# A change to a kernel

A Trainium2 kernel in raw Bass. Each change is traced through the code before it is run; then its result is given, and at the end why.

## The inputs

From the reference program:

~~~python
D_MODEL = 1024
BATCH = 1
SEQ = 512
DEPTH = 2
ROPE_THETA = 10000.0
NORM_EPS = 1e-6
BRANCH_W = D_MODEL // 2
N_BRANCH = 3
GLA_HEADS = 4
GLA_DV = BRANCH_W // GLA_HEADS
GLA_DK = GLA_DV // 2
GLA_RANK = 16
GLA_TAU = 16.0
GLA_CHUNK = 64
GLA_QK_W = GLA_HEADS * GLA_DK
DIFF_HEADS = 4
DIFF_D = BRANCH_W // (2 * DIFF_HEADS)
DIFF_QK_W = DIFF_HEADS * 2 * DIFF_D
DIFF_QBLOCK = 128
DIL_HEADS = 8
DIL_HD = BRANCH_W // DIL_HEADS
DIL_W = DIL_HEADS * DIL_HD
DIL_PATTERNS = ((128, 1), (512, 4), (2048, 16))
DIL_QBLOCK = 64
IN_SPLITS = (
    GLA_QK_W, GLA_QK_W, BRANCH_W, BRANCH_W, GLA_RANK, GLA_RANK,
    DIFF_QK_W, DIFF_QK_W, BRANCH_W, BRANCH_W,
    DIL_W, DIL_W, BRANCH_W, BRANCH_W,
    N_BRANCH * D_MODEL,
)
IN_COLS = sum(IN_SPLITS)
kernel_name = "hybrid_gla_diff_dilated_encoder"
_drawn_inputs = setup_inputs
def setup_inputs(seed: int = 0) -> dict:
    key = jax.random.key(seed)
    ks = jax.random.split(key, 12)
    nrm = jax.random.normal
    return {
        "x": nrm(ks[0], (BATCH, SEQ, D_MODEL), jnp.float32),
        "norm_g": 1.0 + 0.02 * nrm(ks[1], (DEPTH, D_MODEL), jnp.float32),
        "w_in": nrm(ks[2], (DEPTH, D_MODEL, IN_COLS), jnp.float32) * D_MODEL ** -0.5,
        "gla_gate_up": nrm(ks[3], (DEPTH, 2, GLA_RANK, GLA_QK_W), jnp.float32) * GLA_RANK ** -0.5,
        "gla_gate_b": 0.02 * nrm(ks[4], (DEPTH, 2, GLA_QK_W), jnp.float32),
        "gla_norm_g": 1.0 + 0.02 * nrm(ks[5], (DEPTH, GLA_DV), jnp.float32),
        "diff_lambda": 0.1 * nrm(ks[6], (DEPTH, 4, DIFF_D), jnp.float32),
        "diff_norm_g": 1.0 + 0.02 * nrm(ks[7], (DEPTH, 2 * DIFF_D), jnp.float32),
        "w_branch": nrm(ks[8], (DEPTH, N_BRANCH, BRANCH_W, D_MODEL), jnp.float32) * BRANCH_W ** -0.5,
        "w_out": nrm(ks[9], (DEPTH, D_MODEL, D_MODEL), jnp.float32) * D_MODEL ** -0.5,
        "final_norm_g": 1.0 + 0.02 * nrm(ks[10], (D_MODEL,), jnp.float32),
    }
def setup_inputs(seed=0):
    import zlib
    import numpy as np
    out = dict(_drawn_inputs(seed))
    spreads = {}
    factors = {'gla_gate_b': 8.0, 'gla_norm_g': 6.054, 'diff_norm_g': 8.0, 'final_norm_g': 2.918}
    for name, (base, spread) in spreads.items():
        noise = np.random.default_rng([zlib.crc32(name.encode()), seed]).standard_normal(out[name].shape)
        drawn = base * np.exp(spread * noise) if base else spread * noise
        out[name] = __import__('jax').numpy.asarray(drawn.astype(out[name].dtype))
    for name, factor in factors.items():
        out[name] = (out[name] * factor).astype(out[name].dtype)
    return out
~~~

## The kernel

This version passes the check below. Parts that the changes do not touch are left out, as marked.

~~~python
import math
from contextlib import ExitStack
import numpy as np
import concourse.bass as bass
from concourse import mybir
F32 = mybir.dt.float32
F32R = mybir.dt.float32r
U32 = mybir.dt.uint32
ACT = mybir.ActivationFunctionType
ALU = mybir.AluOpType
AX_X = mybir.AxisListType.X
P = 128
DEPTH, S, D = 2, 512, 1024
KT = D // P
QB = S // P
NG = 4
# ... lines 17 to 20 left out
HD = 64
# ... lines 22 to 35 left out
assert sum(LOADS_LAYER) == ROWS_LAYER
SLOT = [1, 2, 0, 3, 0, 1, 2, 3, 0, 1, 2, 3, 0, 1, 2, 0, 3]
VALUES = ["bv", "cv", "av"]
assert len(SLOT) == GU and (GU - 3) % RAW == 2
SPLIT = 4
OUT_SLOT = [3, 1, 2, 0]
# ... lines 42 to 50 stand in the diff
C_GA, C_GD, C_LI, C_DL, NPAR = 0, 1, 2, 4, 260
class Signal:
    def __init__(self, sem, per, credit=0):
        self.sem, self.per, self.credit = sem, per, credit
    def at(self, n, k):
        return self.sem, n * self.per + (self.credit + k)
class Chain:
    def __init__(self, eng, steps, n):
        self.eng, self.steps, self.n, self.k = eng, steps, n, 0
    def did(self, ins):
        ins.then_inc(self.steps.sem, 1)
        self.k += 1
        return self.k
    def need(self, k):
        self.eng.wait_ge(*self.steps.at(self.n, k))
    def last(self):
        self.need(self.k)
# ... lines 68 to 82 left out
def q_of(n, head):
    return 6 * n + head
def high_of(n, head):
# ... lines 86 to 93 stand in the diff
    with ExitStack() as ctx:
        def sb(name, shape, dt=F32):
            return ctx.enter_context(nc.sbuf_tensor(name, shape, dt))
        def bank(name):
            return ctx.enter_context(nc.psum_tensor(name, [P, S], F32))
        def sig(name, per, credit=0):
            return Signal(ctx.enter_context(nc.semaphore(name)), per, credit)
        par = sb("par", [P, C_DL])
        up = sb("up", [P, P + 1])
        sc = sb("sc", [P, 8])
# ... lines 104 to 106 left out
        sums = sb("sums", [P, 16])
        rs = sb("rs", [P, 16])
# ... lines 109 to 114 left out
        ident = sb("ident", [P, P])
        mean = sb("mean", [P, P], F32R)
        big = sb("big", [P, KT, S])
        x, wt = big, big[:, 4:8, :]
        raw, rot = big[:, 0:2, :], big[:, 2:4, :]
        raw_b, rot_b = big[:, 4:6, :], big[:, 6:8, :]
        wt1 = big[:, 0:4, :]
# ... lines 122 to 127 left out
        with nc.sbuf_tensor("group", [P, 3 * NG, S], F32) as group:
            pass
        yl = sb("yl", [P, 3 * NG, S], F32R)
        v = group[:, 0:3, :].rearrange("p a s -> p (a s)").rearrange("p (b c) -> p b c", b=QB)
        sg = group[:, 3:6, :]
# ... lines 133 to 144 left out
        yh = sb("yh", [P, 3 * NG, S], F32R)
        six = sb("six", [P, 6, S])
        probs, sneg = six[:, 0:4, :], six[:, 4:6, :]
        gates = six[:, :, :].rearrange("p (n g) s -> p n g s", n=2)
        w = sb("w", [P, 2, S])
        za = w
        gstage = sb("gstage", [P, 2, S])
# ... lines 152 to 159 stand in the diff
        obank, mbank = bank("obank"), bank("mbank")
        zbanks = score + turn + [obank, mbank]
# ... lines 162 to 173 left out
        gate_done = sig("gate_done", 1)
        glaatt_done = sig("glaatt_done", 1)
# ... lines 176 to 182 stand in the diff
        xr_done = sig("xr_done", 1)
        rx_ready = sig("rx_ready", 1)
# ... lines 185 to 193 left out
        qk_high = sig("qk_high", 4)
        copied = [sig(f"copied{n}", 4 * 16) for n in range(2)]
# ... lines 196 to 203 stand in the diff
        act_grp = sig("act_grp", 4)
        dve_free = sig("dve_free", len(BY_DVE) * NG)
# ... lines 206 to 218 left out
        b_rotated = sig("b_rotated", 1)
        b_parts = sig("b_parts", 1)
# ... lines 221 to 233 stand in the diff
        mixed = sig("mixed", 8, 2)
        dve_mix = sig("dve_mix", 24)
# ... lines 236 to 243 left out
        c_parts = sig("c_parts", 1)
        pool_grp = sig("pool_grp", 3)
# ... lines 246 to 252 stand in the diff
        x_back = sig("x_back", 16)
        gloaded = [sig(f"gloaded{s}", 4 * 16) for s in range(2)]
        s_out = sig("s_out", 16)
        block = ctx.enter_context(nc.Block())
        def free_of(name, L, i):
            if name in BY_DVE:
                return dve_free.at(L, len(BY_DVE) * i + (BY_DVE.index(name) + 1))
# ... lines 260 to 268 left out
        def ul(k):
            return yh[:, KT + k, :] if k < 4 else yl[:, (3, 4, 5, 9)[k - 4], :]
        def gain_of(n, k):
            return gain[:, n * KT + k:n * KT + k + 1]
        def rows_of(head):
            return slice(HD * head, HD * head + HD)
        def low_parts(eng, t, n, head):
            own, other = rows_of(head), rows_of(1 - head)
# ... lines 277 to 299 stand in the diff
        def _(sp):
            for n in range(4):
                t = slice(2 * n, 2 * n + 2)
                sp.dma_start(x[:, t, :], x_d[:, t, :]).then_inc(s_x[n].sem, 16)
            def unit(L, row, slot):
                sp.dma_start(raw_w[:, slot, :, :], w_d[L * ROWS_LAYER + row, :, :].rearrange(
# ... lines 306 to 323 stand in the diff
                sp.wait_ge(*gstored[0].at(L * NG, 0))
                sp.dma_start(gstage[:, 0, 0:4 * HD], par_d[L, :, C_DL:NPAR]).then_inc(s_par.sem, 16)
                for n in range(RAW if L == 0 else 0, RAW + 1):
                    sp.wait_ge(*split_done.at(L, n + 1 - RAW))
                    unit(L, n, arrival(n)[0])
                if L:
                    sp.wait_ge(*x_ready.at(L, 0))
                    sp.dma_start(xkeep_d, x[:, :, :]).then_inc(x_kept.sem, 16)
                with sp.Fori(0, NG) as i:
                    sp.wait_ge(*soft_ready.at(L * NG + i, 0))
                    sp.dma_start(up[:, :], up_d[L * NG + i, :, :]).then_inc(s_up.sem, 16)
                    for j in range(GU):
# ... lines 336 to 346 stand in the diff
                    if row == BRANCH_ROW + 8:
                        sp.wait_ge(*tile_done.at(L, BRANCH_TILE + 1))
                        if L:
                            sp.wait_ge(*x_kept.at(0, 16))
                        sp.dma_start(x[:, :, :], xkeep_d if L else x_d).then_inc(x_back.sem, 16)
            for h, cols in enumerate(halves):
                for k, n in ((3, 2), (0, 2), (5, 2), (7, 1), (2, 1)):
                    if k >= 3:
                        sp.wait_ge(*out_ready.at(h, k + n - 3))
                    else:
                        sp.wait_ge(*out_pool.at(h, k + n))
                    sp.dma_start(out_d[:, k:k + n, cols], y[:, k:k + n, cols]).then_inc(s_out.sem, 16)
            sp.wait_ge(*s_out.at(0, 16 * 10))
        @block.gpsimd
        def _(pool):
            pool.sem_inc(split_done.sem, RAW)
            def split_high(L, i, n, slot, free):
# ... lines 364 to 368 left out
                pool.tensor_scalar(wh[:, slot, :, :], src, 1.0, 1.0, ALU.mult, ALU.mult).then_inc(pool_high.sem, 1)
            def split_low(L, i, n, slot):
# ... lines 371 to 373 left out
                for k in range(0, KT, KT // 2):
                    half = slice(k, k + KT // 2)
                    ins = pool.tensor_tensor(wl[:, slot, half, :], src[:, half, :], wh[:, slot, half, :].bitcast(F32), ALU.subtract)
# ... lines 377 to 380 left out
            for L in range(DEPTH):
# ... lines 382 to 384 left out
                pool.tensor_scalar(wh[:, OUT_SLOT[0], :, :], raw_w[:, arrival(0)[0], :, :], 1.0, 1.0, ALU.mult, ALU.mult).then_inc(pool_high.sem, 1)
# ... lines 386 to 399 left out
                def tiles(i):
                    G = L * NG + i
                    grp = Chain(pool, pool_grp, G)
                    for u in range(4, GU):
                        if u == 3 + UNIT_TILES.index("m1"):
# ... lines 405 to 410 left out
                            pool.tensor_tensor(raw[:, :, :], raw[:, :, :], rot[:, :, :], ALU.add).then_inc(c_rotated.sem, 1)
# ... lines 412 to 431 left out
                for c in range(12):
                    if c == BRANCH_SLOTS:
                        pool.wait_ge(*ab_normed.at((L + 1) * NG, 0))
                        apart(pool)
                        for k in range(2 * NG):
                            pool.tensor_scalar(yh[:, k, :], y[:, k, :], 1.0, 1.0, ALU.mult, ALU.mult).then_inc(yh_ab.sem, 1)
# ... lines 438 to 442 left out
            for h, cols in enumerate(halves):
                for k in range(3):
                    pool.wait_ge(*rx_ready.at(DEPTH + h, 1))
                    pool.wait_ge(*xg_done.at(0, k + 1))
                    apart(pool)
                    pool.tensor_tensor(y[:, k, cols], x[:, k, cols], rx[:, cols], ALU.mult).then_inc(out_pool.sem, 1)
# ... lines 449 to 455 stand in the diff
            act.dma_start(gain[:, :], gain_d).then_inc(s_gain.sem, 16)
            for n in range(RAW):
# ... lines 458 to 460 left out
            def high_unscaled(n, e):
                act.wait_ge(*x_ready.at(n - 1, e + 1))
                act.activation(uh(e), x[:, e, :], ACT.Copy, scale=gain_of(n, e)).then_inc(uh_ready.sem, 1)
# ... lines 464 to 468 left out
            def rsqrt_of_x(n):
                act.wait_ge(*(xsum_done.at(n - 1, 1) if n else xpart_done.at(0, KT)))
                act.activation(rx, mbank[:, :], ACT.Ln, bias=cst[:, 0:1], scale=P / D).then_inc(act_pre.sem, 1)
                act.wait_ge(*act_pre.at(n, 1))
                act.activation(mbank[:, :], rx, ACT.Exp, scale=-0.5).then_inc(xr_done.sem, 1)
                act.activation(rx, rx, ACT.Exp, scale=-0.5).then_inc(rx_ready.sem, 1)
# ... lines 475 to 483 left out
            for L in range(DEPTH):
                rsqrt_of_x(L)
                def high_scaled(*tiles):
                    for k in tiles:
                        act.wait_ge(*t_ready.at(L, k + 1))
                        act.activation(hh[:, k, :], tbanks[k % 3][:, :], ACT.Copy).then_inc(hh_ready.sem, 1)
# ... lines 490 to 495 left out
                def group(i, first):
# ... lines 497 to 559 left out
                    def high_parts(n):
                        act.wait_ge(*(b_rotated, c_rotated)[n].at(G, 1))
                        t = (w, raw)[n]
                        for head in range(2):
                            own = rows_of(head)
                            act.activation(yh[own, q_of(n, head):high_of(n, head) + 1:2, :], t[own, 0:2, :], ACT.Copy).then_inc(qk_high.sem, 1)
                    def copy_rows(n, tile, head, src):
                        other = rows_of(1 - src)
                        act.dma_start(yh[other, tile(n, head), :].bitcast(F32), yh[rows_of(src), tile(n, head), :].bitcast(F32)).then_inc(copied[n].sem, 16)
# ... lines 569 to 592 left out
                    act.activation(kend[:, :, :], turn[0][:, :].rearrange("p (b c) -> p b c", b=QB), ACT.Copy).then_inc(kend_ready.sem, 1)
                    swap_halves("ck")
                    copy_low(0)
                    def tanh_gate(k, name):
                        have(name)
                        act.activation(sg[:, k, :], proj[T[name] % 2][:, :], ACT.Tanh, scale=0.5).then_inc(tanh_done.sem, 1)
                    def merge_gate(m):
                        have(f"m{m}")
                        act.wait_ge(*gstored[m % 2].at(G, 16 * (m // 2)))
                        free(act.activation(gstage[:, m % 2, :], proj[T[f"m{m}"] % 2][:, :], ACT.Tanh, scale=0.5))
                        act.wait_ge(*free_of(f"m{m}", L, i))
                        act.dma_start(gate_d[i * 6 + m, :, :], gstage[:, m % 2, :]).then_inc(gstored[m % 2].sem, 16)
# ... lines 605 to 624 stand in the diff
                    exp(0)
                    exp(1)
# ... lines 627 to 672 stand in the diff
                with act.Fori(1, NG) as i:
                    group(i, False)
                act.wait_ge(*y_read.at((L + 1) * NG, 0))
                load_gates(0)
                load_gates(1)
                for k in range(2 * NG, 3 * NG):
                    act.activation(yh[:, k, :], y[:, k, :], ACT.Copy).then_inc(yh_c.sem, 1)
# ... lines 680 to 684 left out
                for e in range(KT if L + 1 < DEPTH else KT - 1):
# ... lines 686 to 688 left out
                    elif e < 3:
                        act.wait_ge(*xsq_done.at(DEPTH, e + 1))
                        act.activation(x[:, e, :], x[:, e, :], ACT.Copy, scale=gain_of(DEPTH, e)).then_inc(xg_done.sem, 1)
            act.wait_ge(*xacc_done.at(DEPTH, KT - 6))
            for h, cols in enumerate(halves):
# ... lines 694 to 696 left out
                act.activation(rcol[:, 2 * h:2 * h + 2], last_mean[h][:, 0:2], ACT.Sqrt, bias=cst[:, 0:1], scale=P / D).then_inc(std_done.sem, 1)
                act.wait_ge(*spread.at(h, 2))
                act.activation(rx[:, cols], last_r_copied[h][:, cols], ACT.Copy).then_inc(rx_ready.sem, 1)
        @block.vector
        def _(dve):
            dve.sem_inc(y_read.sem, 1)
            dve.sem_inc(z_read.sem, 6)
            dve.sem_inc(x_ready.sem, 8)
            dve.sem_inc(mixed.sem, 2)
# ... lines 706 to 714 left out
            def add_square(n, e):
# ... lines 716 to 718 left out
                dve.tensor_tensor(six[:, 0, :], six[:, 0, :], six[:, sq_slot(e), :], ALU.add).then_inc(xacc_done.sem, 1)
            def low_unscaled(n, e):
                dve.wait_ge(*uh_ready.at(n, e + 1))
                dve.scalar_tensor_tensor(ul(e), x[:, e, :], gain_of(n, e), uh(e).bitcast(F32), ALU.mult, ALU.subtract).then_inc(ul_ready.sem, 1)
# ... lines 723 to 726 left out
            for L in range(DEPTH):
# ... lines 728 to 742 left out
                dve.tensor_tensor(turn[1][rows, :], turn[1][rows, :], rx[rows, :], ALU.mult).then_inc(low_scaled.sem, 1)
                dve.wait_ge(*low_scaled.at(L, 1))
                dve.tensor_copy(low[rows, :], turn[1][rows, :]).then_inc(low_rounded.sem, 1)
                dve.wait_ge(*low_rounded.at(L, 1))
                dve.tensor_tensor(low[more, :], turn[1][rows, :], low[rows, :].bitcast(F32), ALU.subtract).then_inc(low_ready.sem, 1)
# ... lines 748 to 757 left out
                def lambda_scales():
# ... lines 759 to 763 left out
                    chain.did(dve.tensor_scalar(sc[:, 4:5], par[:, C_GD:C_GD + 1], par[:, C_LI + 1:C_LI + 2], 0.5, ALU.mult, ALU.mult))
                    chain.last()
                    chain.close()
                    apart(dve)
                def group(i, first):
                    G = L * NG + i
# ... lines 770 to 776 stand in the diff
                        return ins.then_inc(dve_free.sem, 1)
                    dve.wait_ge(*gate_done.at(G, 1))
                    dve.tensor_scalar(rest, turn[0][:, :], up[:, P:P + 1], 0.0, ALU.add, ALU.min).then_inc(min_done.sem, 1)
                    dve.wait_ge(*soft_ready.at(G, 1))
                    grp.did(dve.tensor_tensor(rest, rest, qhat, ALU.subtract))
# ... lines 782 to 796 left out
                    for t, m in ((qhat, 0), (cum, 1), (rest, 1)):
                        ins = dve.tensor_tensor(t, raw[:, m, :], t, ALU.mult)
# ... lines 799 to 805 left out
                    dve.tensor_tensor(w[:, :, :], raw_b[:, :, :], rot_b[:, :, :], ALU.add).then_inc(b_rotated.sem, 1)
                    for head in range(2):
                        dve.wait_ge(*qk_high.at(G, head + 1))
# ... lines 809 to 822 left out
                    dve.tensor_tensor(attsum[:, :], att[:, 0, :], att[:, 1, :], ALU.add).then_inc(att_ready.sem, 1)
                    def row_max(j):
                        dve.wait_ge(*score_done.at(G, j + 1))
                        if j < 8:
                            dve.tensor_reduce(negmax[:, j:j + 1], score[j % 2][:, :], AX_X, ALU.max, negate=True).then_inc(max_ready.sem, 1)
                        else:
                            b = j % 4
# ... lines 830 to 836 stand in the diff
                    silu(1, "bg")
                    dve.wait_ge(*upd_done.at(G, 1))
                    f, b = slice(0, DK), slice(DK, P)
                    def update(n):
                        return (mbank if n % 2 else turn[1])[:, (n // 2) * DV:(n // 2 + 1) * DV]
                    for n in range(NC - 1):
# ... lines 843 to 845 left out
                        dve.scalar_tensor_tensor(state[f, n + 1, :], state[f, n, :], decay[f, n:n + 1], update(n)[f, :], ALU.mult, ALU.add)
                        ins = dve.scalar_tensor_tensor(state[b, r - 1, :], state[b, r, :], decay[b, r:r + 1], update(r)[b, :], ALU.mult, ALU.add)
# ... lines 848 to 872 stand in the diff
                            dve.wait_ge(*exp_done.at(G, c + 1))
                            grp.did(dve.reciprocal(rs[:, a:a + 2], sums[:, a:a + 2]))
                            grp.last()
                            dve.tensor_scalar(rs[:, c:c + 1], rs[:, c:c + 1], sc[:, 2:3], None, ALU.mult).then_inc(rs_ready.sem, 1)
                        else:
                            j = u + 4
                            dve.wait_ge(*exp_done.at(G, j + 1))
# ... lines 880 to 900 stand in the diff
                            dve.tensor_tensor(sq_low, mbank[:, :], sq_high.bitcast(F32), ALU.subtract).then_inc(sq_low_done.sem, 1)
# ... lines 902 to 940 stand in the diff
                with dve.Fori(1, NG) as i:
                    group(i, False)
                for k in range(3 * NG):
                    dve.wait_ge(*high_of_y(L, k))
                    dve.tensor_tensor(yl[:, k, :], y[:, k, :], yh[:, k, :].bitcast(F32), ALU.subtract).then_inc(yl_ready.sem, 1)
                mix = Chain(dve, dve_mix, L)
                for d in range(KT):
                    dve.wait_ge(*gloaded[d % 2].at(L, 16 * (d // 2 + 1)))
                    for g in range(3):
# ... lines 950 to 956 left out
                        dve.scalar_tensor_tensor(dst, gates[:, d % 2, g, :], 1.0, zbanks[zt % 6][:, :], ALU.add, ALU.mult).then_inc(z_read.sem, 1)
# ... lines 958 to 967 left out
                for e in range(KT if L + 1 < DEPTH else KT - 1):
                    dve.wait_ge(*tile_done.at(L, OUT_TILE + e + 1))
                    dve.scalar_tensor_tensor(x[:, e, :], proj[e % 2][:, :], 0.5, x[:, e, :], ALU.mult, ALU.add).then_inc(x_ready.sem, 1)
# ... lines 971 to 977 left out
            def last_update(h):
                dve.wait_ge(*tile_done.at(DEPTH - 1, OUT_TILE + KT + h))
                dve.scalar_tensor_tensor(x[:, KT - 1, halves[h]], last_out[h][:, halves[h]], 0.5, x[:, KT - 1, halves[h]],
                                         ALU.mult, ALU.add).then_inc(x_ready.sem, 1)
            def last_inverse(h):
                dve.wait_ge(*std_done.at(h, 1))
                dve.reciprocal(rcol[:, 2 * h:2 * h + 2], rcol[:, 2 * h:2 * h + 2]).then_inc(inv_done.sem, 1)
# ... lines 985 to 998 left out
        def _(pe):
# ... lines 1000 to 1018 left out
            for L in range(DEPTH):
# ... lines 1020 to 1026 left out
                def first_values():
                    def part(b, k, x_part, w_part, start, stop):
# ... lines 1029 to 1060 left out
                def group(i, first):
# ... lines 1062 to 1078 left out
                    def fill(steps):
                        nonlocal filled
                        while steps:
                            tile, k = divmod(filled, KT)
                            n = min(steps, KT - k)
                            project(FILLERS[tile], range(k, k + n))
                            filled, steps = filled + n, steps - n
# ... lines 1086 to 1131 left out
                    def scores(p):
                        if p == 0:
                            pe.wait_ge(*copied[0].at(G, 64))
                            pe.wait_ge(*att_ready.at(G, 1))
                        elif p < 5:
                            pe.wait_ge(*exp_done.at(G, 2 * p))
                        else:
                            pe.wait_ge(*max_ready.at(G, 2 * p))
                        if p == 4:
                            pe.wait_ge(*copied[1].at(G, 64))
# ... lines 1142 to 1159 stand in the diff
                                last = pe.matmul(dst, v[:, k, cols], weights[k], start=(k == 0), stop=(k == QB - 1))
                        last.then_inc(out_done.sem, 1)
                    def mean_of(dst, n):
                        pe.wait_ge(*sq_low_done.at(G, n))
                        pe.matmul(dst[:, :], mean[:, :], sq_high, start=True, stop=False)
                        pe.matmul(dst[:, :], mean[:, :], sq_low, start=False, stop=True).then_inc(out_done.sem, 1)
# ... lines 1166 to 1168 left out
                    fill(5)
                    pe.wait_ge(*state_ready.at(G, 1))
                    for b in range(QB):
                        t = slice(P * b, P * b + P)
                        pe.matmul(obank[:, t], v[:, b, 0:DV], attsum[:, t], start=(b == 0), stop=False, skip_group_check=True)
                        for n in (2 * b, 2 * b + 1):
# ... lines 1175 to 1212 stand in the diff
                with pe.Fori(0, 2) as half:
                    for c in range(6):
                        pe.wait_ge(*split_done.at(L, half * 6 + (BRANCH_ROW + c + 1)))
                        for is_low in range(2):
                            for zt in (2 * c, 2 * c + 1):
                                if not is_low:
                                    pe.wait_ge(*z_read.at(L, half * 12 + (zt - 5)))
# ... lines 1220 to 1277 left out
def tables():
    half = HD // 2
    inv = (1.0 / THETA ** (np.arange(0, HD, 2, dtype=np.float32) / HD)).astype(np.float32)
    ang = np.arange(S, dtype=np.float32)[:, None] * inv[None, :]
    lane = np.arange(P) % half
# ... lines 1283 to 1289 stand in the diff
    logs = np.where(count > 0, np.log(np.maximum(count, 1)), -1e30).astype(np.float32)
    t = np.arange(S) % CH
    cmask = np.ones((P, S), np.float32)
    cmask[:DK, t == 0] = 0
    cmask[DK:, t == CH - 1] = 0
    a, b = np.arange(P)[:, None], np.arange(P)[None, :]
# ... lines 1296 to 1305 left out
    at = columns()
# ... lines 1307 to 1324 left out
    for half in range(2):
# ... lines 1326 to 1350 left out
def kernel(x, norm_g, w_in, gla_gate_up, gla_gate_b, gla_norm_g, diff_lambda, diff_norm_g, w_branch, w_out, final_norm_g):
# ... lines 1352 to 1354 left out
        np.asarray(a) for a in (x, norm_g, w_in, gla_gate_up, gla_gate_b, gla_norm_g, diff_lambda, diff_norm_g, w_branch,
                                w_out, final_norm_g))
    cos, sin, lmask, cmask, gmask, ident = tables()
    arrays = {
        "x_t": np.ascontiguousarray(x.reshape(S, KT, P).transpose(2, 1, 0)),
        "weights": stream(w_in, w_branch, w_out),
        "params": parameters(gla_norm_g, diff_lambda, diff_norm_g),
        "decay_w": decay_projections(gla_gate_up, gla_gate_b),
# ... lines 1363 to 1374 stand in the diff
~~~

## The check

Each version is built for the chip and then run in the instruction-level simulator with its race detector on. The run must end, and the outputs must be finite and agree with the reference within bounds. A version can fail by a data race, a semaphore race, a deadlock, NaN or inf, wrong values, a read of memory that it has not written, or a refusal by the build. The simulator fills memory that was never written with NaN and refuses most reads of bytes that still belong to an earlier tile. The race detector takes semaphore waits and drains, with what follows from them, as order. Queue order serves between TensorE's matmuls and transposes, except in the row-tile case below; on another engine it does not order a compute instruction's write after an earlier compute instruction's read, whatever the distance. It also counts as data races, when nothing orders them, two engines on one PSUM bank and 32-partition quadrant, reads included; two matmuls from different row tiles of one tiling mode into one bank and quadrant; and two Pool instructions in which different Q7 cores both read or both write the same 16 partitions, the cores being counted from each operand's start partition. A wait on an engine's compute instruction covers its earlier compute instructions. Most reads of SBUF or PSUM bytes last written under another tensor's name are refused, padding included.

## Change 1, to the kernel above

~~~diff
--- before.py
+++ after.py
@@ -42,9 +42,10 @@
 BRANCH_SLOTS = 3
 LAYER_TILES = 1 + NG * NT + 24 + 8
 BRANCH_TILE, OUT_TILE = 1 + NG * NT, 1 + NG * NT + 24
-VIA = list(range(4,8))
-BY_PE = [u for u in range(12) if u not in VIA]
-PAIRS = len(VIA) // 2
+UNITS = 12
+PAIRS = UNITS // 2
+PAIR_BUFFERS = 3
+ROWS_AHEAD = 2 * P + 1
 FILLERS = ["cg", "m0", "m1", "m2", "m3", "m4", "m5"]
 BY_DVE = ["ag", "bg", "cg"]
 BY_ACT = [n for n in TILES if n not in BY_DVE]
@@ -86,8 +87,11 @@
     return 6 * n + 2 + head
 def low_of(n, head):
     return 6 * n + 4 + head
-def steps_of_weights():
-    return sum(2 if u in VIA else 3 for u in range(4)) + sum(1 for u in range(4, 12) if u not in VIA)
+def query_block(t, b):
+    first = 2 * P * (b // 2) + b % 2
+    return t[:, first:first + 2 * P - 1:2]
+def rows_past(b):
+    return 2 * P * (b // 2) + b % 2
 def unit_of(j):
     return j // 2 if j < 8 else j - 4
 def build(nc, x_d, w_d, par_d, up_d, gain_d, cos_d, sin_d, lmask_d, cmask_d, gmask_d, ident_d, out_d, gate_d, xkeep_d, turned_d):
@@ -152,8 +156,9 @@
         cos = sb("cos", [P, S])
         sin = sb("sin", [P, S])
         cmask = sb("cmask", [P, S])
-        lmask = sb("lmask", [P, 2 * S - P])
+        lmask = sb("lmask", [P, S + ROWS_AHEAD])
         gmask = sb("gmask", [P, 2, P], U32)
+        pair_spare = sb("pair_spare", [P, 2, 2, S])
         proj = [bank("proj0"), bank("proj1")]
         score = [bank("score0"), bank("score1")]
         turn = [bank("turn0"), bank("turn1")]
@@ -176,7 +181,6 @@
         kturn_done = sig("kturn_done", 1)
         upd_done = sig("upd_done", 1)
         score_done = sig("score_done", 16)
-        turn_done = sig("turn_done", len(BY_PE))
         out_done = sig("out_done", 5)
         act_free = sig("act_free", len(BY_ACT) * NG, 2)
         xsq_done = sig("xsq_done", KT)
@@ -196,8 +200,7 @@
         tanh_done = sig("tanh_done", 3)
         kend_ready = sig("kend_ready", 1)
         exp_done = sig("exp_done", 16)
-        wt_ready = sig("wt_ready", len(BY_PE), 1)
-        scaled = sig("scaled", len(VIA))
+        scaled = sig("scaled", UNITS)
         sq_done = sig("sq_done", 2)
         sq_high_done = sig("sq_high_done", 2)
         r_done = sig("r_done", 1)
@@ -221,13 +224,12 @@
         att_ready = sig("att_ready", 1)
         state_ready = sig("state_ready", 1)
         max_ready = sig("max_ready", 16)
-        w_ready = sig("w_ready", len(BY_PE))
-        rs_ready = sig("rs_ready", len(VIA))
-        turned_32 = sig("turned_32", len(VIA))
+        rs_ready = sig("rs_ready", UNITS)
+        turned_32 = sig("turned_32", UNITS)
         y_read = sig("y_read", 3, 1)
         sq_low_done = sig("sq_low_done", 2)
         s_mean = sig("s_mean", 0)
-        dve_grp = sig("dve_grp", 15 + steps_of_weights())
+        dve_grp = sig("dve_grp", 23)
         ab_normed = sig("ab_normed", 1)
         yl_ready = sig("yl_ready", 3 * NG)
         z_read = sig("z_read", 24, 6)
@@ -246,7 +248,8 @@
         out_pool = sig("out_pool", 3)
         pool_high = sig("pool_high", ROWS_LAYER)
         sent = [sig(f"sent{m}", 16) for m in range(PAIRS)]
-        back = sig("back", PAIRS * 64)
+        back_b = sig("back_b", 2 * 64)
+        back_c = sig("back_c", 4 * 64)
         swapped = sig("swapped", 2 * 64)
         gstored = [sig(f"gstored{s}", 3 * 16, 16) for s in range(2)]
         x_kept = sig("x_kept", 16)
@@ -277,23 +280,15 @@
             return eng.tensor_tensor(yh[other, q_of(n, head):low_of(n, head) + 1:4, :], t[own, 0:2, :],
                                      yh[own, q_of(n, head):high_of(n, head) + 1:2, :].bitcast(F32), ALU.subtract)
         def by_quarter(t, n):
-            return t.rearrange("p n s -> p (n s)").rearrange("p (c k n j) -> p k c n j", c=4, k=QB, n=2)[:, :, :, n, :]
-        def paired(t):
-            return t.rearrange("p k s -> p (k s)").rearrange("p (m k e) -> p m k e", m=2, k=QB)
+            return t.rearrange("p n s -> p (n s)").rearrange("p (c k j n) -> p k c j n", c=4, k=QB, n=2)[:, :, :, :, n]
+        def by_pair(t):
+            return t.rearrange("p k s -> p (k s)").rearrange("p (m a e) -> p m a e", m=2, a=4)
+        def keys_of(t, k):
+            return t.rearrange("p k s -> p (k s)").rearrange("p (a k e) -> p a k e", a=8, k=QB)[:, :, k, :]
+        def in_eighths(t):
+            return t.rearrange("p (a e) -> p a e", a=8)
         def pair_buffer(m):
-            return group[:, 8:10, :] if m == 1 else w
-        def by_token(t, b):
-            pair = t[:, 2 * P * (b // 2):2 * P * (b // 2) + 2 * P]
-            return pair.rearrange("p (a n j) -> p a n j", a=4, n=2)[:, :, b % 2, :]
-        def tokens(t, b):
-            return t[:, P * b:P * b + P].rearrange("p (a j) -> p a j", a=4)
-        def weights_used(G, u):
-            return turned_32.at(G, VIA.index(u) + 1) if u in VIA else w_ready.at(G, BY_PE.index(u) + 1)
-        def w_free(G, u):
-            if u in VIA:
-                m = VIA.index(u) // 2
-                return sent[m - 2].at(G, 16) if m >= 2 else turn_done.at(G, len([n for n in BY_PE if n < u]))
-            return turn_done.at(G, BY_PE.index(u - 2) + 1)
+            return (w, pair_spare[:, 0, :, :], pair_spare[:, 1, :, :])[m % PAIR_BUFFERS]
         def apart(eng):
             eng.sem_inc(s_passed.sem, 1)
         @block.sync
@@ -306,18 +301,19 @@
                     "p (t c) -> p t c", c=P)).then_inc(loaded[slot].sem, 16)
             def send(G, m):
                 sp.wait_ge(*turned_32.at(G, 2 * m + 2))
-                sp.dma_start(turned_d[m, :, :, :].rearrange("x p j -> p x j"), pair_buffer(m)[:, :, :].rearrange("p n s -> p (n s)").rearrange(
-                    "p (x j) -> p x j", j=64)).then_inc(sent[m].sem, 16)
+                sp.dma_start(turned_d[m, :, :], pair_buffer(m)[:, :, :].rearrange("p n s -> p (n s)")).then_inc(sent[m].sem, 16)
             def bring(G, m):
-                u = VIA[2 * m]
-                if u == 4:
+                if m == 2:
                     sp.wait_ge(*c_parts.at(G, 1))
                     apart(sp)
+                if m == 4:
+                    sp.wait_ge(*out_done.at(G, 3))
+                    apart(sp)
                 sp.wait_ge(*sent[m].at(G, 16))
-                weights = paired(wt1 if u < 8 else wt)
+                weights = by_pair(wt1 if m in (2, 3) else wt)
                 for c in range(4):
-                    sp.dma_start(weights[32 * c:32 * c + 32, u % 4 // 2, :, :].rearrange("i k (a j) -> i (k a) j", j=64),
-                                 turned_d[m, QB * c:QB * c + QB, :, :].rearrange("x (a i) j -> i (x a) j", i=32)).then_inc(back.sem, 16)
+                    sp.dma_start(weights[32 * c:32 * c + 32, m % 2, :, :],
+                                 turned_d[m, :, :].rearrange("(a i) (c e) -> i c a e", a=4, c=4)[:, c, :, :]).then_inc((back_b if m < 2 else back_c).sem, 16)
             for L in range(DEPTH):
                 sp.wait_ge(*y_read.at(L * NG, 0))
                 sp.dma_start(par[:, :], par_d[L, :, 0:C_DL]).then_inc(s_par.sem, 16)
@@ -336,11 +332,20 @@
                         last = 4 + j - RAW if j >= RAW else 4 + max(n for n in range(GU) if n % RAW == j) - GU
                         sp.wait_ge(*split_done.at(L, i * GU + (last + 1)))
                         unit(L, i * GU + (4 + j), arrival(4 + j)[0])
+                        if j == 14:
+                            send(L * NG + i, 0)
                         if j == 15:
-                            send(L * NG + i, 0)
+                            bring(L * NG + i, 0)
                     send(L * NG + i, 1)
-                    bring(L * NG + i, 0)
                     bring(L * NG + i, 1)
+                    send(L * NG + i, 2)
+                    bring(L * NG + i, 2)
+                    send(L * NG + i, 3)
+                    bring(L * NG + i, 3)
+                    send(L * NG + i, 4)
+                    bring(L * NG + i, 4)
+                    send(L * NG + i, 5)
+                    bring(L * NG + i, 5)
                 for row in range(BRANCH_ROW + RAW, ROWS_LAYER):
                     sp.wait_ge(*split_done.at(L, row - RAW + 1))
                     unit(L, row, arrival(row)[0])
@@ -449,7 +454,6 @@
         @block.scalar
         def _(act):
             act.sem_inc(act_free.sem, 2)
-            act.sem_inc(wt_ready.sem, 1)
             act.sem_inc(soft_ready.sem, 1)
             for s in range(2):
                 act.sem_inc(gstored[s].sem, 16)
@@ -605,20 +609,13 @@
                     def exp(j):
                         act.wait_ge(*max_ready.at(G, j + 1))
                         if j >= 4:
-                            act.wait_ge(*weights_used(G, unit_of(j - 4)))
+                            act.wait_ge(*turned_32.at(G, unit_of(j - 4) + 1))
                         src, k = (score[j % 2][:, :], 1.0) if j < 8 else (sneg[:, j % 2, :], -1.0)
                         act.activation(probs[:, j % 4, :], src, ACT.Exp, bias=negmax[:, j:j + 1], scale=k,
                                        accum_out=sums[:, j:j + 1]).then_inc(exp_done.sem, 1)
-                    def turned(u):
-                        act.wait_ge(*turn_done.at(G, BY_PE.index(u) + 1))
-                        if u == 8:
-                            act.wait_ge(*out_done.at(G, 3))
-                        part = wt[:, :, u * P:u * P + P] if u < 4 else paired(wt)[:, u % 4 // 2, :, u % 2 * P:u % 2 * P + P]
-                        act.activation(part, turn[u % 2][:, :].rearrange("p (k q) -> p k q", k=QB),
-                                       ACT.Copy).then_inc(wt_ready.sem, 1)
                     def scale(u):
                         j = 2 * u if u < 4 else u + 4
-                        act.wait_ge(*rs_ready.at(G, VIA.index(u) + 1))
+                        act.wait_ge(*rs_ready.at(G, u + 1))
                         act.activation(probs[:, j % 4, :], probs[:, j % 4, :], ACT.Copy, scale=rs[:, j:j + 1]).then_inc(scaled.sem, 1)
                     tanh_gate(0, "ag")
                     tanh_gate(1, "bg")
@@ -627,46 +624,45 @@
                     for u in range(4):
                         exp(2 * u + 2)
                         exp(2 * u + 3)
+                        scale(u)
                         if u == 0:
                             high_parts(1)
                             act.wait_ge(*out_done.at(G, 1))
                             act.activation(mbank[:, :], obank[:, :], ACT.Square).then_inc(sq_done.sem, 1)
                             act.activation(sq_high, obank[:, :], ACT.Square).then_inc(sq_high_done.sem, 1)
-                        turned(u)
-                        if u == 0:
                             copy_high(1)
                             tanh_gate(2, "cg")
                         if u == 1:
                             copy_low(1)
                         if u >= 2:
                             merge_gate(u - 2)
+                    scale(4)
+                    exp(10)
+                    scale(5)
+                    exp(11)
+                    scale(6)
+                    exp(12)
+                    scale(7)
+                    exp(13)
                     act.wait_ge(*out_done.at(G, 3))
                     act.activation(sqb[:, :], obank[:, :], ACT.Square).then_inc(sq_done.sem, 1)
                     act.wait_ge(*out_done.at(G, 2))
                     act.activation(sq_high, obank[:, :], ACT.Square).then_inc(sq_high_done.sem, 1)
-                    scale(4)
-                    exp(10)
-                    scale(5)
-                    exp(11)
                     merge_gate(2)
-                    scale(6)
-                    exp(12)
-                    scale(7)
-                    exp(13)
+                    scale(8)
+                    exp(14)
+                    scale(9)
+                    exp(15)
+                    scale(10)
+                    scale(11)
+                    merge_gate(3)
                     act.wait_ge(*out_done.at(G, 2))
                     grp.did(act.activation(rr[:, 0, :], mbank[:, :], ACT.Ln, bias=cst[:, 0:1]))
                     act.wait_ge(*out_done.at(G, 4))
                     grp.did(act.activation(rr[:, 1, :], obank[:, :], ACT.Ln, bias=cst[:, 0:1]))
                     grp.last()
                     act.activation(rr[:, :, :], rr[:, :, :], ACT.Exp, scale=-0.5).then_inc(r_done.sem, 1)
-                    turned(8)
-                    turned(9)
-                    merge_gate(3)
-                    exp(14)
-                    exp(15)
-                    turned(10)
                     merge_gate(4)
-                    turned(11)
                     merge_gate(5)
                     grp.close()
                 group(0, True)
@@ -770,7 +766,6 @@
                     grp = Chain(dve, dve_grp, G)
                     dve.wait_ge(*up_rounded.at(G, 1))
                     dve.tensor_tensor(up_low[:, :], up[:, 0:P], up_high[:, :].bitcast(F32), ALU.subtract).then_inc(up_ready.sem, 1)
-                    dve.wait_ge(*wt_ready.at(G, 0))
                     def have(name):
                         dve.wait_ge(*tile_done.at(L, i * NT + (T[name] + 2)))
                     def free(ins):
@@ -830,7 +825,7 @@
                             if j >= 10:
                                 dve.wait_ge(*exp_done.at(G, j - 1))
                             apart(dve)
-                            dve.tensor_tensor_reduce(sneg[:, j % 2, :], score[j % 2][:, :], lmask[:, S - P - P * b:2 * S - P - P * b], -1.0, 3.0e38,
+                            dve.tensor_tensor_reduce(sneg[:, j % 2, :], score[j % 2][:, :], lmask[:, ROWS_AHEAD - rows_past(b):S + ROWS_AHEAD - rows_past(b)], -1.0, 3.0e38,
                                                      ALU.add, ALU.min, negmax[:, j:j + 1]).then_inc(max_ready.sem, 1)
                     row_max(0)
                     row_max(1)
@@ -848,25 +843,6 @@
                         if n < NC - 2:
                             grp.did(ins)
                     ins.then_inc(state_ready.sem, 1)
-                    def weights(u):
-                        if u < 4:
-                            if u >= 2:
-                                dve.wait_ge(*w_free(G, u))
-                            a, c = 2 * u, 2 * u + 1
-                            dve.wait_ge(*exp_done.at(G, c + 1))
-                            grp.did(dve.reciprocal(rs[:, a:a + 2], sums[:, a:a + 2]))
-                            grp.last()
-                            grp.did(dve.tensor_scalar(rs[:, c:c + 1], rs[:, c:c + 1], sc[:, 2:3], None, ALU.mult))
-                            grp.did(dve.tensor_scalar(w[:, u % 2, :], probs[:, a % 4, :], rs[:, a:a + 1], None, ALU.mult))
-                            grp.last()
-                            dve.scalar_tensor_tensor(w[:, u % 2, :], probs[:, c % 4, :], rs[:, c:c + 1], w[:, u % 2, :],
-                                                     ALU.mult, ALU.add).then_inc(w_ready.sem, 1)
-                        else:
-                            j = u + 4
-                            dve.wait_ge(*exp_done.at(G, j + 1))
-                            grp.did(dve.reciprocal(rs[:, j:j + 1], sums[:, j:j + 1]))
-                            grp.last()
-                            dve.tensor_scalar(probs[:, j % 4, :], probs[:, j % 4, :], rs[:, j:j + 1], None, ALU.mult).then_inc(w_ready.sem, 1)
                     def inverse(u):
                         if u < 4:
                             a, c = 2 * u, 2 * u + 1
@@ -880,21 +856,22 @@
                             dve.reciprocal(rs[:, j:j + 1], sums[:, j:j + 1]).then_inc(rs_ready.sem, 1)
                     def turn_32(u):
                         j = 2 * u if u < 4 else u + 4
-                        dve.wait_ge(*scaled.at(G, VIA.index(u) + 1))
+                        dve.wait_ge(*scaled.at(G, u + 1))
                         if u < 4:
-                            dve.wait_ge(*rs_ready.at(G, VIA.index(u) + 1))
+                            dve.wait_ge(*rs_ready.at(G, u + 1))
                             grp.did(dve.scalar_tensor_tensor(probs[:, j % 4, :], probs[:, (j + 1) % 4, :], rs[:, j + 1:j + 2], probs[:, j % 4, :],
                                                              ALU.mult, ALU.add))
                             grp.last()
-                        if u >= 2:
-                            dve.wait_ge(*w_free(G, u))
-                        dve.transpose(by_quarter(pair_buffer(VIA.index(u) // 2)[:, :, :], u % 2), probs[:, j % 4, :].rearrange("p (k c j) -> p k c j", k=QB, c=4)).then_inc(turned_32.sem, 1)
+                        if u % 2 == 0 and u // 2 >= PAIR_BUFFERS:
+                            dve.wait_ge(*sent[u // 2 - PAIR_BUFFERS].at(G, 16))
+                        dve.transpose(by_quarter(pair_buffer(u // 2)[:, :, :], u % 2), probs[:, j % 4, :].rearrange("p (k c j) -> p k c j", k=QB, c=4)).then_inc(turned_32.sem, 1)
                     dve.wait_ge(*b_parts.at(G, 1))
+                    inverse(0)
                     row_max(2)
                     row_max(3)
-                    weights(0)
+                    turn_32(0)
                     for u in range(1, 4):
-                        weights(u)
+                        inverse(u)
                         if u == 1:
                             dve.wait_ge(*sq_done.at(G, 1))
                             dve.wait_ge(*sq_high_done.at(G, 1))
@@ -902,39 +879,33 @@
                             dve.scalar_tensor_tensor(y[:, i, :], obank[:, :], sc[:, 3:4], sg[:, 0, :], ALU.mult, ALU.mult).then_inc(y_read.sem, 1)
                         row_max(2 * u + 2)
                         row_max(2 * u + 3)
+                        turn_32(u)
                         if u == 1:
                             silu(2, "cg")
-                    inverse(4)
-                    row_max(10)
-                    turn_32(4)
+                    for u in range(4, 8):
+                        inverse(u)
+                        row_max(u + 6)
+                        turn_32(u)
                     dve.wait_ge(*sq_done.at(G, 2))
                     dve.wait_ge(*sq_high_done.at(G, 2))
                     dve.tensor_tensor(sq_low, sqb[:, :], sq_high.bitcast(F32), ALU.subtract).then_inc(sq_low_done.sem, 1)
                     dve.scalar_tensor_tensor(y[:, NG + i, :], obank[:, :], sc[:, 4:5], sg[:, 1, :], ALU.mult, ALU.mult).then_inc(y_read.sem, 1)
-                    inverse(5)
-                    row_max(11)
-                    turn_32(5)
-                    inverse(6)
-                    row_max(12)
-                    row_max(13)
-                    turn_32(6)
-                    inverse(7)
-                    turn_32(7)
-                    weights(8)
+                    inverse(8)
                     row_max(14)
-                    weights(9)
+                    turn_32(8)
+                    inverse(9)
                     row_max(15)
+                    turn_32(9)
+                    inverse(10)
+                    turn_32(10)
+                    inverse(11)
+                    turn_32(11)
                     dve.wait_ge(*r_done.at(G, 1))
                     dve.wait_ge(*y_read.at(G, 2))
                     grp.did(dve.tensor_tensor(y[:, i, :], y[:, i, :], rr[:, 0, :], ALU.mult))
                     dve.tensor_tensor(y[:, NG + i, :], y[:, NG + i, :], rr[:, 1, :], ALU.mult).then_inc(ab_normed.sem, 1)
-                    weights(10)
-                    weights(11)
                     dve.wait_ge(*out_done.at(G, 5))
-                    h0, h1 = rows_of(0), rows_of(1)
-                    for b in range(QB):
-                        dve.scalar_tensor_tensor(tokens(y[h0, 2 * NG + i, :], b), by_token(mbank[h0, :], b), 0.5, tokens(sg[h0, 2, :], b), ALU.mult, ALU.mult)
-                    dve.scalar_tensor_tensor(y[h1, 2 * NG + i, :], mbank[h1, :], 0.5, sg[h1, 2, :], ALU.mult, ALU.mult).then_inc(y_read.sem, 1)
+                    dve.scalar_tensor_tensor(y[:, 2 * NG + i, :], mbank[:, :], 0.5, sg[:, 2, :], ALU.mult, ALU.mult).then_inc(y_read.sem, 1)
                     dve.wait_ge(*y_read.at(G, 3))
                     grp.close()
                 group(0, True)
@@ -1142,18 +1113,9 @@
                         n = p // 4
                         for half in range(2):
                             head, b = (half, p) if n == 0 else ((p - 4) // 2, 2 * (p % 2) + half)
-                            q = slice(P * b, P * b + P)
-                            pe.matmul(score[half][:, :], yh[:, q_of(n, head), q], yh[:, high_of(n, head), :], start=True, stop=False)
-                            pe.matmul(score[half][:, :], yh[:, q_of(n, head), q], yh[:, low_of(n, head), :], start=False, stop=True).then_inc(score_done.sem, 1)
-                    def turn_weights(u):
-                        turned = BY_PE.index(u)
-                        pe.wait_ge(*w_ready.at(G, turned + 1))
-                        if turned >= 2:
-                            pe.wait_ge(*wt_ready.at(G, turned - 1))
-                        for k in range(QB):
-                            part = w[:, u % 2, P * k:P * k + P] if u < 4 else probs[:, u % 4, P * k:P * k + P]
-                            last = pe.transpose(turn[u % 2][:, P * k:P * k + P], part, ident[:, :])
-                        last.then_inc(turn_done.sem, 1)
+                            queries = query_block(yh[:, q_of(n, head), :], b)
+                            pe.matmul(score[half][:, :], queries, yh[:, high_of(n, head), :], start=True, stop=False)
+                            pe.matmul(score[half][:, :], queries, yh[:, low_of(n, head), :], start=False, stop=True).then_inc(score_done.sem, 1)
                     def values(*products):
                         for k in range(QB):
                             for dst, cols, weights in products:
@@ -1175,38 +1137,28 @@
                             t = slice(CH * n, CH * n + CH)
                             last = pe.matmul(obank[:, t], state[:, n, :], qhat[:, t], start=False, stop=(n == NC - 1), skip_group_check=True)
                     last.then_inc(out_done.sem, 1)
-                    turn_weights(0)
                     for u in range(1, 4):
                         scores(u + 1)
                         fill(5)
                         if u == 1:
                             mean_of(mbank, 1)
-                        turn_weights(u)
-                    fill(3)
-                    pe.wait_ge(*wt_ready.at(G, 4))
-                    values((obank[:, :], slice(P, 2 * P), [wt[:, k, :] for k in range(QB)]))
                     scores(5)
+                    fill(5)
+                    scores(6)
+                    fill(5)
+                    pe.wait_ge(*y_read.at(G, 1))
+                    pe.wait_ge(*back_b.at(G, 2 * 64))
+                    values((in_eighths(obank[:, :]), slice(P, 2 * P), [keys_of(wt, k) for k in range(QB)]))
+                    scores(7)
                     fill(6)
                     pe.wait_ge(*y_read.at(G, 2))
                     mean_of(obank, 2)
-                    scores(6)
-                    fill(4)
-                    scores(7)
-                    fill(3)
-                    turn_weights(8)
-                    fill(2)
-                    turn_weights(9)
-                    fill(8)
-                    turn_weights(10)
-                    fill(2)
-                    turn_weights(11)
-                    fill(4)
+                    fill(16)
                     assert filled == KT * len(FILLERS)
                     pe.wait_ge(*r_done.at(G, 1))
-                    pe.wait_ge(*back.at(G, PAIRS * 64))
-                    pe.wait_ge(*wt_ready.at(G, len(BY_PE)))
-                    values((mbank[0:HD, :].rearrange("p (m e) -> p m e", m=2), slice(2 * P, 2 * P + HD), [paired(wt1)[:, :, k, :] for k in range(QB)]),
-                           (mbank[HD:P, :].rearrange("p (m e) -> p m e", m=2), slice(2 * P + HD, 3 * P), [paired(wt)[:, :, k, :] for k in range(QB)]))
+                    pe.wait_ge(*back_c.at(G, 4 * 64))
+                    values((in_eighths(mbank[0:HD, :]), slice(2 * P, 2 * P + HD), [keys_of(wt1, k) for k in range(QB)]),
+                           (in_eighths(mbank[HD:P, :]), slice(2 * P + HD, 3 * P), [keys_of(wt, k) for k in range(QB)]))
                 group(0, True)
                 with pe.Fori(1, NG) as i:
                     group(i, False)
@@ -1283,7 +1235,8 @@
     sign = np.where(np.arange(P) % HD < half, -1.0, 1.0).astype(np.float32)
     cos = np.cos(ang)[:, lane].T
     sin = np.sin(ang)[:, lane].T * sign[:, None]
-    ahead = np.arange(P)[:, None] + (S - P) - np.arange(2 * S - P)[None, :]
+    row = 2 * np.arange(P)
+    ahead = row[:, None] + ROWS_AHEAD - np.arange(S + ROWS_AHEAD)[None, :]
     count = np.zeros(ahead.shape, np.int64)
     for window, dil in PATTERNS:
         count += (ahead % dil == 0) & (np.abs(ahead) // dil <= window // (2 * dil))
@@ -1363,12 +1316,12 @@
         "gains": np.ascontiguousarray(np.concatenate([norm_g, final_norm_g[None]]).reshape((DEPTH + 1) * KT, P).T),
         "cos_t": cos, "sin_t": sin, "lmask_t": lmask, "cmask_t": cmask, "gmask_t": gmask, "ident_t": ident,
     }
-    nc = bacc.Bacc("TRN2", target_bir_lowering=False, num_devices=1, dynamic_dma_scratch_size=8192)
+    nc = bacc.Bacc("TRN2", target_bir_lowering=False, num_devices=1, dynamic_dma_scratch_size=4096)
     args = [nc.dram_tensor(n, a.shape, mybir.dt.from_np(a.dtype), kind="ExternalInput").ap() for n, a in arrays.items()]
     out = nc.dram_tensor("out_t", (P, KT, S), F32, kind="ExternalOutput").ap()
     gate_scratch = nc.dram_tensor("gate_scratch", (3 * KT, P, S), F32, kind="Internal").ap()
     x_scratch = nc.dram_tensor("x_scratch", (P, KT, S), F32, kind="Internal").ap()
-    turn_scratch = nc.dram_tensor("turn_scratch", (PAIRS, 16, P, 64), F32, kind="Internal").ap()
+    turn_scratch = nc.dram_tensor("turn_scratch", (PAIRS, P, 2 * S), F32, kind="Internal").ap()
     build(nc, *args, out, gate_scratch, x_scratch, turn_scratch)
     r = run(nc, [arrays], core_ids=[0])
     return np.ascontiguousarray(r.results[0]["out_t"].transpose(2, 1, 0)).reshape(1, S, D)
~~~

### Trace

1. The hunks, in order.
 - Constants: `VIA` and `BY_PE` go. `UNITS = 12`, `PAIRS` becomes 6, `PAIR_BUFFERS = 3`, `ROWS_AHEAD = 257`.
 - Helpers: `query_block` and `rows_past` give stride-2 query blocks.
 - SBUF: `lmask` goes from 896 to 769 columns; `pair_spare` [P,2,2,S] is new.
 - Semaphores: `turn_done`, `wt_ready`, `w_ready` go; `scaled`, `rs_ready`, `turned_32` count 12; `dve_grp` counts 23; `back` splits into `back_b` and `back_c`.
 - Views: `by_quarter`, `by_pair`, `keys_of`, `in_eighths`, `pair_buffer`.
 - Sync: `send` and `bring` run for six pairs.
 - Scalar: `turned` goes, `scale` runs for all units, the order changes.
 - Vector: `weights` goes, `turn_32` runs for all, the last multiply is one instruction.
 - Tensor: `turn_weights` goes, `scores` takes strided queries, `values` takes 3-D operands.
 - Host: mask table, DMA scratch 8192 to 4096, `turn_scratch` shape.

2. Query blocks. b=0 gives 0:255:2, b=3 gives 257:512:2; each has 128 elements. Row p of block b is query 256(b//2)+b%2+2p. Branch b has no mask, so only its rows permute. For branch c the table is `ahead = 2p + 257 - col`, and the slice starts at 257-`rows_past(b)`, so `ahead` = 2p+rows_past-s, query minus key. The slices run from 0:512 (b=3) to 257:769 (b=0), inside 769. The stationary operand is now stepped by two elements inside a partition; the Trainium skill describes operands as steps and counts along the partition, with the partition from dim 0, and this has that form. Its speed does not matter here.

3. Does the turned layout give natural order? Within 32x32 blocks, input row 32a+j and key 128k+32c+i go to partition 32a+i, and `(c k j n)` puts them at 256c+64k+2j+n. The query is 256m+64a+2j+n, so 2j+n is a contiguous index e of 64. `send` writes [P,1024] unchanged. `bring` takes `(a i) (c e) -> i c a e` at c, [32,4,256], into partitions 32c..32c+31 at pair m%2, also [32,4,256]. Partition 32c+i then holds (m,a,k,e), and `keys_of` reads eight runs of 64 at k: queries 64(4m+a)+e. `in_eighths` writes them in the same order. The natural order justifies the single final `scalar_tensor_tensor`. The transpose output has three free dims of 4-byte elements with step 2, in SBUF; source and output shapes are both [P,4,4,32]. Both n of a pair fill the 1024 columns before `send`, which waits for `turned_32` 2m+2.

4. Chain count. The old sum was 15 + 4·3 + 4 = 31. The base of 15 stays; `inverse(u<4)` adds one and `turn_32(u<4)` adds one, giving 15+8 = 23. For u≥4 neither counts. This equals the constant.

5. Fill count. Old printed fills are 5+15+3+6+4+3+2+8+2+4 = 52; new ones are 5+15+5+5+6+16 = 52. The other 4 of 56 stand earlier, in left-out lines, unchanged.

6. Start of the softmax pipeline. Vector: `inverse(0)` needs `exp_done` 2, then row maxima 2 and 3, then `turn_32(0)`. Scalar: exps 2 and 3, then `scale(0)`. `exp(4)` needs `turned_32` 1, and `row_max(4)` comes after `inverse(1)`, which needs only `exp_done` 4. Tensor's `scores(2)` also needs `exp_done` 4. `mean_of(mbank, 1)` needs the square difference, issued before `row_max(4)`. `silu(2)` needs `cg` at 8 steps; 4+5 were filled. No cycle.

7. Middle. `exp(8)` needs `turned_32` 3, from `turn_32(2)`, before `inverse(3)`. `merge_gate(1)` needs m1, step 24: 4+5+15 = 24, reached in the u=3 fill. Then `scale(4)` waits for `exp_done` 9; `row_max(10)` needs `scores(5)`, which needs maxima 8 and 9. `turn_32(4)`, `row_max(11)`, `scores(6)`, `row_max(12)` and `row_max(13)` follow likewise.

8. Can Tensor's new `back_b` wait close a cycle before `scores(7)`? It needs bring(0) and bring(1), and send(1) comes after the Sync loop's j=16. Rows 0..`RAW` load first and j loads row 4+j, so `RAW` is 3 and j=16 waits for row 17, unit 16. By `SLOT` that unit uses slot 3, last used by unit 11. If the last seven units are the fillers, unit 11 is m0, finished at step 16; Tensor has filled 34. Unit 15 follows 12, step 24. Pool's exact frees are left out, but these orders do not need the blocked Tensor. send(1) needs `turn_32(3)`, which needs `scores(4)` only. It closes.

9. Later half. `turn_32(6)`, `(8)`, `(10)` wait for `sent[0]`, `[1]`, `[2]`. send(2) precedes bring(2), so `sent[2]` cannot depend on `turn_32(10)`. bring(4) waits for `out_done` 3, the third increment (`obank`, mean 1, values b). Scalar's square waits for it after `exp(13)`, which needs `row_max(13)` from `scores(6)`. `fill(16)` writes m4 after `merge_gate(2)` and m5 after `merge_gate(3)`; the latter follows `scale(11)`, whose maxima need `scores(7)`, already issued. The final `back_c` needs four brings; 4·64 matches four DMAs of 16 each.

10. Overwrites of weights. bring(0) and bring(1) write `wt`, which is `raw_b` and `rot_b`; Vector's rotation add precedes `turned_32` on one engine, and a wait covers earlier instructions. bring(2) keeps `c_parts` before `wt1`, over `raw` and `rot`. bring(4) overwrites `wt` only after values b read it. Waits are on full totals of `back_b` and `back_c`, so DMAs sharing a semaphore cannot mislead; the Trainium skill's DMA page warns about intermediate counts.

11. Pair buffers. m=0 and m=3 use `w`, after `b_parts`; m=3 waits for `sent[0]`. For the next group, `out_done` 5 implies `back_c`, hence every send completed and each DRAM slot was read. m=1,4 and m=2,5 use the two halves of `pair_spare`, guarded alike.

12. `probs`. `scale` reads after `rs_ready`, which follows Vector's `exp_done` wait. `turn_32` adds in place after `scaled`, then `grp.last()`, then transposes. `exp(j)` for j≥4 waits for `turned_32` of the unit in that slot: exp(11) reuses slot 3, unit 3; exp(12) unit 4; exp(15) unit 7. Each is covered.

13. PSUM. Values b overwrite `obank` after `y_read` 1: Vector's multiply follows `sq_done` and `sq_high_done`, so Scalar's reads are over. `mean_of(obank, 2)` waits for `y_read` 2 likewise. `mbank` is rewritten after `r_done`, and Vector reads it at `out_done` 5. The turn banks lose readers only.

14. Space. `pair_spare` adds 8192 bytes per partition, `lmask` loses 508, scratch loses 4096: net 3588. The total cannot be formed, since declarations are left out. Two more semaphores net (six `sent` for two, two `back` for one, three removed) are small against the 256 on the core, of which some are reserved. The aliases of `sqb` are also left out.

15. Weighing. No fault was found. The riskiest access is bring(4) into `wt` while values b may read it; `sp.wait_ge(*out_done.at(G, 3))` closes it. What remains is unseen space and the builder's acceptance of the stride-2 operands. The forecast is a pass.

Verdict before the run: it passes the check (chance of passing: 75 in 100).

### Result

The version passed the check. It also gave the right result on a Trainium2 chip.

## Why change 1 passed

A near version read memory that it had not written, or went out of bounds:

~~~text
RuntimeError: Attempt to read data for sbuf tensor yl (id: 30) accessed memory that's potentially conflicting with
  - group (line 132, 
~~~

From that version to this one:

~~~diff
--- before.py
+++ after.py
@@ -159,5 +159,5 @@
         lmask = sb("lmask", [P, S + ROWS_AHEAD])
         gmask = sb("gmask", [P, 2, P], U32)
-        pair_spare = sb("pair_spare", [P, 2, S])
+        pair_spare = sb("pair_spare", [P, 2, 2, S])
         proj = [bank("proj0"), bank("proj1")]
         score = [bank("score0"), bank("score1")]
@@ -289,5 +289,5 @@
             return t.rearrange("p (a e) -> p a e", a=8)
         def pair_buffer(m):
-            return (w, group[:, 8:10, :], pair_spare)[m % PAIR_BUFFERS]
+            return (w, pair_spare[:, 0, :, :], pair_spare[:, 1, :, :])[m % PAIR_BUFFERS]
         def apart(eng):
             eng.sem_inc(s_passed.sem, 1)
~~~

The easiest place to break was the second pair buffer. The printed code opens `group` and closes it with `pass`, then declares `yl` with the same [P, 12, 512] shape, and the message shows that the two overlap. The deciding rule is the check's: most reads of bytes last written under another tensor's name are refused.

The near version returned `group[:, 8:10, :]` for m=1 and m=4, so `dve.transpose` wrote those planes as `group`, and a read under `yl` met them. Which read is not shown; the declarations of several scratch views are left out, and `ul` is one printed user of `yl` plane 9.

The passing line is `return (w, pair_spare[:, 0, :, :], pair_spare[:, 1, :, :])[m % PAIR_BUFFERS]`, whose second and third buffers lie in a tensor of their own, written and read only as pair buffers; m=0 and m=3 stay in `w`. Reuse is guarded by `dve.wait_ge(*sent[u // 2 - PAIR_BUFFERS].at(G, 16))`.

The kernel before the change also used those planes, but only for units 6 and 7. Those came after `row_max(12)`, whose `scores(6)` followed `mean_of(obank, 2)`. In the new order that buffer is written already for units 2 and 3, and again for 8 and 9. That this shift exposed the read is likely, not shown.

The trace in hindsight. The forecast was right. Steps 3, 9, 10 and 11 decide it: the layout comes out in natural query order, and the waits cover the buffers. Recounted from the code: chain 23, fills 52 of 56, a net 3588 bytes, `RAW` 3. One sentence of the trace is false: step 13 says that the turn banks lose readers only, but with `turn_weights` they also lose Tensor's transposes, which wrote them. Nothing else in the trace rests on it.

Step 11 tests only the reuse of the pair buffers; it does not say that `pair_spare`, a tensor of its own, is what keeps the second and third buffers out of the overlap of `group` with `yl`, and the last step ranks another access as riskiest. Step 8 assumed the filler order of the last units, and step 14 left the space total open. The result settles both doubts, along with the stride-2 operands.

To carry over. When a change makes a scratch buffer live earlier or more often in a group, check every other name over the same bytes for a read that follows; here a separate tensor avoided it.
